# A change to a kernel

A Trainium2 kernel in raw Bass. Each change is traced through the code before it is run; then its result is given, and at the end why.

## The inputs

From the reference program:

~~~python
D_MODEL = 1024
BATCH = 1
SEQ = 256
DEPTH = 2
D_MIX = D_MODEL
HEAD_DIM = 64
M_WIDTH = D_MIX // 2
M_HEAD_DIM = 128
M_HEADS = M_WIDTH // M_HEAD_DIM
M_CHUNK = 64
CONV_W = 4
B_WIDTH = D_MIX // 4
B_HEADS = B_WIDTH // HEAD_DIM
MOBA_BLOCK = 256
MOBA_TOPK = 3
N_WIDTH = D_MIX // 4
N_HEADS = N_WIDTH // HEAD_DIM
CMP_LEN = 32
CMP_STRIDE = 16
CMP_HIDDEN = 128
SEL_BLOCK = 64
SEL_TOPK = 16
WINDOW = 512
Q_BLOCK = 64
D_FF = 4 * D_MODEL
ROPE_THETA = 500000.0
ROT_DIM = HEAD_DIM // 4
NORM_EPS = 1e-6
NEG = -1e30
BIG = 1e9
SPLITS = ((M_WIDTH,) * 4 + (M_HEADS, M_HEADS)
          + (B_WIDTH,) * 3
          + (N_WIDTH,) + (HEAD_DIM,) * 6
          + (3 * N_HEADS,))
D_IN = sum(SPLITS)
SPLIT_POINTS = tuple(int(v) for v in np.cumsum(SPLITS)[:-1])
GRID_W = 64
CTX_LEN = 256
N_MIXERS = 2
N_HEADS_2 = 8
N_KV_HEADS = 2
HEAD_DIM_2 = D_MODEL // N_HEADS_2
KV_REP = N_HEADS_2 // N_KV_HEADS
QKV_DIM = (N_HEADS_2 + 2 * N_KV_HEADS) * HEAD_DIM_2
Q_BLOCK_2 = 128
N_MOD = 6
def setup_inputs(seed=0):
    out = dict(first_inputs(seed))
    for name, value in second_inputs(seed + 1).items():
        if name != "x":
            out[name + "_2"] = value
    return out
def setup_inputs(seed=0):
    import zlib
    import numpy as np
    out = dict(_drawn_inputs(seed))
    spreads = {}
    factors = {'m_norm': 5.06,
     'moba_qk_norm': 8.0,
     'nsa_q_norm': 8.0,
     'nsa_k_norm': 8.0,
     'cmp_pe': 8.0,
     'norm_mix': 3.067,
     'ctx_2': 4.45,
     'norm1_gain_2': 8.0,
     'norm2_gain_2': 8.0,
     'q_norm_gain_2': 8.0,
     'k_norm_gain_2': 8.0,
     'attn_sinks_2': 8.0}
    for name, (base, spread) in spreads.items():
        noise = np.random.default_rng([zlib.crc32(name.encode()), seed]).standard_normal(out[name].shape)
        drawn = base * np.exp(spread * noise) if base else spread * noise
        out[name] = __import__('jax').numpy.asarray(drawn.astype(out[name].dtype))
    for name, factor in factors.items():
        out[name] = (out[name] * factor).astype(out[name].dtype)
    return out
~~~

## The kernel

This version passes the check below. Parts that the changes do not touch are left out, as marked.

~~~python
from contextlib import ExitStack
import numpy as np
import concourse.bass as bass
from concourse import mybir
P = 128
F32 = mybir.dt.float32
U32 = mybir.dt.uint32
ALU = mybir.AluOpType
ACT = mybir.ActivationFunctionType
AX = mybir.AxisListType.X
D = 1024
KT = D // P
S = 256
NT = S // P
# ... lines 15 to 19 left out
HD = 64
# ... lines 21 to 23 left out
NAT = NG * HD + 12
D_IN = NAT0 + NAT
D_FF = 4 * D
NC_CMP = S // 16 - 1
CMP_H = 128
H2, KV2, HD2 = 8, 2, 128
N_MOD = 6
PH, TOPK, NK = 8, 16, 128
# ... lines 32 to 38 stand in the diff
    parts = {}
    i = np.arange(P)
    parts["ident"] = np.eye(P)
    parts["caus"] = np.concatenate([np.zeros((P, P)), np.where(i[None, :] <= i[:, None], 0.0, NEG)], 1)
    parts["causT"] = np.where(i[:, None] <= i[None, :], 0.0, NEG)
    tq = np.arange(S).reshape(NT, P).T[:, :, None]
    seen = (np.arange(NC_CMP) * 16 + 31)[None, None, :] <= tq
    parts["cmp_add"] = np.where(seen, 0.0, NEG).reshape(P, -1)
    parts["cmp_on"] = np.where(seen, 1.0, 0.0).reshape(P, -1)
    pos = np.arange(S, dtype=np.float32)
# ... lines 49 to 52 left out
    half = HD2 // 2
    inv2 = (np.float32(10000.0) ** (-np.arange(0, half, 2, dtype=np.float32) / np.float32(half))).astype(np.float32)
    row = np.repeat(np.arange(S // 64), 64).astype(np.float32)
    col = np.tile(np.arange(64), S // 64).astype(np.float32)
    ang2 = np.concatenate([row[:, None] * inv2, col[:, None] * inv2], 1).astype(np.float32)
    parts["cos2"], parts["sin2"] = per_tile(np.cos(ang2)), per_tile(np.sin(ang2))
    near = np.abs(pos[:, None] - pos[None, :]) <= 128
    win = np.concatenate([np.where(near, 0.0, NEG), np.zeros((S, S))], 1)
# ... lines 61 to 66 left out
    parts["ones"] = np.ones((P, S))
# ... lines 68 to 74 left out
class Pace:
    def __init__(self):
        self.ends, self.bus = {}, 0.0
        self.gathered, self.gap = 0.0, GAP_US[0]
# ... lines 79 to 99 left out
    def step(self, lane, us, after, count):
        lane.clock = max(lane.clock, self.of(after)) + us
        self.ends[(id(count[0]), count[1])] = lane.clock + STEP_US
    def transfer(self, lane, us, after, count):
# ... lines 104 to 106 left out
        self.ends[(id(count[0]), count[1])] = self.bus
class Lane:
# ... lines 109 to 128 left out
    def do(self, fn, *after):
        if self.pace is not None:
            self.pace.advance(max(self.clock, self.pace.of(after)))
            self.pace.step(self, fn.__dict__.get("us", SMALL_US), after, (self.sem, self.n + 1))
        self.n += 1
        self.steps.append((fn, self.waits(after), self.sem, 1))
        return (self.sem, self.n)
    def dma(self, count, out, in_, *after, scattered=False):
        count.n += 16
        if self.pace is not None:
            self.pace.transfer(self, int(np.prod(in_.shape)) * 4 / DMA_BYTES_PER_US, after, (count.sem, count.n))
        self.steps.append((lambda e: e.dma_start(out, in_, allow_slow_non_contiguous=scattered), self.waits(after), count.sem, 16))
        return (count.sem, count.n)
    def play(self, e):
        for fn, waits, sem, by in self.steps:
# ... lines 144 to 151 left out
        self.bufs, self.free, self.i = bufs, [[] for _ in bufs], 0
    def take(self):
        i = self.i % len(self.bufs)
        self.i += 1
        free, self.free[i] = self.free[i], None
        assert free is not None, "a buffer is taken before its last reader is known"
        return i, self.bufs[i], free
    def done(self, i, *counts):
        self.free[i] = list(counts)
class Stage:
    def __init__(self, nc, sems, psum, pace=None):
        self.nc, self.sems, self.used, self.pace = nc, sems, 0, pace
        self.pe, self.dve, self.act, self.pool, self.sp = (Lane(self.sem(), pace) for _ in range(5))
        self.soft = []
        self.ps = Turns([psum[:, 2 * i:2 * i + 2, :] for i in range(4)])
# ... lines 167 to 169 left out
    def count(self):
        return Count(self.sem())
# ... lines 172 to 177 left out
    def run(self):
        with self.nc.Block() as block:
            block.sync(lambda e: self.sp.play(e))
# ... lines 181 to 185 left out
class Stream:
    def __init__(self, st, ring, plan):
        self.st, self.ring, self.plan = st, ring, plan
        self.counts = [st.count() for _ in ring]
        self.short = st.count()
        if any(len(p) > 2 for p in plan):
            st.soft.append(self.short)
        self.loaded, self.asked, self.at = [], 0, 0
        for _ in ring:
            self.load()
    def load(self, *after):
        if self.asked < len(self.plan):
            i = self.asked % len(self.ring)
            view, *parts = self.plan[self.asked]
            dst = view(self.ring[i])
            if len(parts) == 1:
                landed = self.st.sp.dma(self.counts[i], dst, parts[0], *after)
            else:
                for j, src in enumerate(parts):
                    landed = self.st.pool.dma(self.short, dst[:, j], src, *after)
            self.loaded.append((dst, landed))
            self.asked += 1
    def take(self):
        self.at += 1
        return self.loaded[self.at - 1]
    def done(self, *counts):
        self.load(*counts)
# ... lines 213 to 215 left out
def mm_group(pairs):
    def fn(e):
        last = None
        for out, terms in pairs:
            for i, (a, b) in enumerate(terms):
                last = e.matmul(out, a, b, start=(i == 0), stop=(i == len(terms) - 1))
        return last
    fn.us = sum(len(terms) * int(np.prod(terms[0][1].shape[1:])) for _, terms in pairs) * COLUMN_US
    return fn
# ... lines 225 to 236 left out
def tt(out, a, b, op):
    return timed(lambda e: e.tensor_tensor(out, a, b, op), out)
def stt(out, a, s, b, op0, op1):
    return timed(lambda e: e.scalar_tensor_tensor(out=out, in0=a, scalar=s, in1=b, op0=op0, op1=op1), out)
# ... lines 241 to 246 left out
def af(out, a, func, bias=None, scale=1.0, acc=None):
    def fn(e):
        kw = {} if acc is None else {"accum_out": acc}
        if bias is not None:
            kw["bias"] = bias
# ... lines 252 to 255 left out
def flat(ap, pattern, **kw):
    return ap.rearrange(pattern, **kw)
def wide(ap, shape, *axes):
    for a in axes:
        ap = ap.unsqueeze(a)
    return ap.to_broadcast(shape)
class Memory:
    def __init__(self, nc, ctx, prefix=""):
        self.nc, self.ctx, self.prefix = nc, ctx, prefix
    def __call__(self, name, shape, dt=F32):
        return self.ctx.enter_context(self.nc.sbuf_tensor(f"sb_{self.prefix}{name}", shape, dt))
# ... lines 267 to 269 left out
def sigmoid_of(st, out, a, *after):
    t = st.dve.do(ts(out, a, -EXP_MAX, None, ALU.max), *after)
    t = st.act.do(af(out, out, ACT.Exp, scale=-1.0), t)
    t = st.dve.do(ts(out, out, 1.0, None, ALU.add), t)
    return st.dve.do(recip(out, out), t)
def in_turn(steps, width):
    waiting, running = list(steps), []
    while waiting or running:
        while waiting and len(running) < width:
            running.append(waiting.pop(0))
        for g in list(running):
            try:
# ... lines 282 to 288 stand in the diff
    chunk = lambda w, c0, n: (lambda slot: slot[:, 0:KT * n].rearrange("p (k n) -> p k n", k=KT),
                              w.rearrange("o (k p) n -> p (o k) n", p=P)[:, :, c0:c0 + n])
    w_in, w_out, w1, w2 = at("w_in"), at("w_out"), at("w_ff1"), at("w_ff2")
    nat_w = [(NAT0 - 8, 476), (NAT0 - 8 + 476, 476), (NAT0 - 8 + 952, NAT + 8 - 952)]
    plan = [chunk(w_in, 0, 512), chunk(w_in, 512, 512), chunk(w_in, 1024, 512), chunk(w_in, 1536, 512)]
# ... lines 294 to 299 stand in the diff
              w2.rearrange("o (c f p) n -> c p (o f) n", p=P, f=4)[c]) for c in range(8)]
    hn = sb["hn"]
    hT = sb["hT"]
    arena, attn, sq, N = sb["arena"], sb["attn"], sb["sq"], sb["N"]
    QKp = attn[:, 0:2072].rearrange("p (k n) -> p k n", k=KT)
    qk = attn[:, 2072:4120].rearrange("p (k n) -> p k n", k=KT)
    W1 = attn[:, 4120:4632].rearrange("p (h n) -> p h n", h=MH)
    v_aug = attn[:, 4632:5664].rearrange("p (t h d) -> p t h d", t=NT, h=MH)
    cb = attn[:, 5664:6144]
    QN = arena[:, 0:3072].rearrange("p (t s d) -> p t s d", t=NT, d=HD)
    QT = arena[:, 3072:6144].rearrange("p (s n) -> p s n", n=S)
    og = arena[:, 6144:7168].rearrange("p (t n) -> p t n", t=NT)
    W0 = arena[:, 7168:8192].rearrange("p (h n) -> p h n", h=MH)
    uT = arena[:, :].rearrange("p (f n) -> p f n", n=S)
    sig = sq[:, 0:2048]
    rows = N[0:8, :, :].rearrange("p t n -> p (t n)")[:, 0:D]
    small = sb["small"]
    at_small = [0]
    def sm(n, rows=P):
        a = at_small[0]
        at_small[0] += n
        return small[0:rows, a:a + n]
    par = st.count()
    for r, name, n in ((0, "conv_qk", 4), (4, "norm_mix", 1), (5, "norm_ffn", 1)):
        act.dma(par, rows[r:r + n, :], at(name).rearrange("o (a n) -> (o a) n", a=1) if n == 1 else at(name).rearrange("o a n -> (o a) n"))
    act.dma(par, rows[6:7, 0:MW], at("m_norm"))
    pe_rows = sb["pe_rows"]
    act.dma(par, pe_rows[0:32, :], at("cmp_pe").rearrange("o k (j two) d -> (o k j) (two d)", two=2))
    g6 = sb["g6"]
    act.dma(par, g6[:, 0:2, :], at("moba_qk_norm").rearrange("o a d -> o (a d)").to_broadcast([P, 2 * HD]).rearrange("p (a d) -> p a d", a=2))
    act.dma(par, g6[:, 2, :], at("nsa_q_norm").to_broadcast([P, HD]))
    act.dma(par, g6[:, 3:6, :], at("nsa_k_norm").rearrange("o a d -> o (a d)").to_broadcast([P, 3 * HD]).rearrange("p (a d) -> p a d", a=3))
    cw2 = sb["cw2"]
    act.dma(par, cw2[:, :, :], at("cmp_w2").rearrange("o k h d -> h (o k) d"))
    bif = sm(2, 4)
    have_par = act.dma(par, bif, at("b_if").rearrange("o (g h) -> h (o g)", g=2), scattered=True)
    ws = Stream(st, ring, plan)
    cols = sb["cols"]
    i, ps, free = st.ps.take()
    pc = ps[:, 0, 0:64].rearrange("p (k r) -> p k r", r=8)
    t = pe.do(turned([(pc[:, k, 0:7 if k < 4 else 6], rows[0:7 if k < 4 else 6, k * P:(k + 1) * P]) for k in range(KT)]
# ... lines 341 to 343 left out
    peT = sm(32)
    have_pe = dve.do(cp(peT, ps[:, 0, 64:96]), t)
    st.ps.done(i, have_pe)
    def norm_to_T(gain_col, *after):
        ss, rs = sm(NT), sm(NT)
        a = [act.do(af(hn[:, t, :], x[:, t, :], ACT.Square, acc=ss[:, t:t + 1]), *after) for t in range(NT)]
        r = rms_scale(st, rs, ss, D, NT, C("m05")[:, 0:NT], a)
        ready = []
        for t in range(NT):
            b = dve.do(ts(hn[:, t, :], x[:, t, :], rs[:, t:t + 1], None, ALU.mult), r)
            i, ps, free = st.ps.take()
            c = pe.do(turned([(ps[:, k // 4, (k % 4) * P:(k % 4 + 1) * P], hn[:, t, k * P:(k + 1) * P]) for k in range(KT)], ident), b, free)
            d = dve.do(tt(hT[:, :, t * P:(t + 1) * P], flat(ps, "p b (k n) -> p (b k) n", k=4),
                          wide(cols[:, :, gain_col:gain_col + 1], [P, KT, P]), ALU.mult), c, have_cols)
            st.ps.done(i, d)
            ready.append(d)
# ... lines 360 to 362 left out
    for c in range(2):
        w, landed = ws.take()
        last = []
        for half in range(2):
            i, ps, free = st.ps.take()
            t = pe.do(mm_group([(ps[:, 0, b * S:(b + 1) * S],
                                 [(w[:, k, (2 * half + b) * P:(2 * half + b + 1) * P], hT[:, k, :]) for k in range(KT)])
                                for b in range(2)]), landed, ready_h, free)
            blk = 4 * c + 2 * half
            e = act.do(af(QKp[:, blk:blk + 2, 3:3 + S], ps[:, 0, :].rearrange("p (b n) -> p b n", b=2), ACT.Copy), t)
            st.ps.done(i, e)
            last.append(e)
            for b in range(blk, blk + 2):
                y = dve.do(ts(qk[:, b, :], QKp[:, b, 0:S], cols[:, b, 0:1], None, ALU.mult), e, pad0, have_cols)
                for j in range(1, 4):
                    y = dve.do(stt(qk[:, b, :], QKp[:, b, j:j + S], cols[:, b, j:j + 1], qk[:, b, :], ALU.mult, ALU.add), y)
        ws.done(t)
    qkf = qk[:, :, :].rearrange("p b n -> p (b n)")
    t = sigmoid_of(st, sig, qkf, y)
    have_qk = dve.do(tt(qkf, qkf, sig, ALU.mult), t)
    def natural(out, w, landed, c0, n, off=0):
        i, ps, free = st.ps.take()
        t = pe.do(mm_group([(ps[:, t, 0:n], [(hT[:, k, t * P:(t + 1) * P], w[:, k, c0:c0 + n]) for k in range(KT)])
                            for t in range(NT)]), landed, ready_h, free)
        return i, ps, t
    w, landed = ws.take()
    i, ps, t = natural(None, w, landed, 0, MW)
# ... lines 390 to 392 left out
    ws.done(t)
    w, landed = ws.take()
    i, ps, t = natural(None, w, landed, 0, MW)
    t2 = dve.do(ts(og[:, :, :], ps[:, :, :], -EXP_MAX, None, ALU.max), t)
    st.ps.done(i, t2)
    ws.done(t)
# ... lines 399 to 401 left out
    w, landed = ws.take()
    gi, gps, free = st.ps.take()
    gates = pe.do(mm_group([(gps[0:MH, 0, g * S:(g + 1) * S], [(w[:, k, g * MH:(g + 1) * MH], hT[:, k, :]) for k in range(KT)])
                            for g in range(2)]), landed, ready_h, free)
    i, ps, t = natural(None, w, landed, 8, 468)
    e = act.do(af(N[:, :, 0:468], ps[:, :, 0:468], ACT.Copy), t)
    st.ps.done(i, e)
    ws.done(t)
    base = 468
    for c in range(2):
        w, landed = ws.take()
        n = nat_w[c + 1][1]
        i, ps, t = natural(None, w, landed, 0, n)
        have_N = act.do(af(N[:, :, base:base + n], ps[:, :, 0:n], ACT.Copy), t)
        st.ps.done(i, have_N)
        ws.done(t)
        base += n
    hT_free = t
    rI, rF, rA, rL, rB, rC, rM, rN = (sb["sq"][0:MH, j * S:(j + 1) * S] for j in range(8))
    t = dve.do(ts(rI, gps[0:MH, 0, 0:S], bif[:, 0:1], None, ALU.add), gates)
# ... lines 422 to 431 left out
    i, ps, free = st.ps.take()
# ... lines 433 to 439 left out
    bi, bps, free = st.ps.take()
# ... lines 441 to 464 left out
        i, ps, free = st.ps.take()
# ... lines 466 to 500 left out
    for s0_, n_, g0_, gain in ((0, 4, 0, 0), (4, 4, 4, 1), (8, 4, 12, 2), (16, 4, 12, 2), (12, 2, 18, 4), (14, 2, 20, 5)):
        for tl in range(NT):
            src = sqh[:, tl, g0_:g0_ + n_, :] if n_ == 4 else sqh[:, tl, g0_:g0_ + 1, :].to_broadcast([P, 2, HD])
            slots = dve.do(tt(QN[:, tl, s0_:s0_ + n_, :], src, g6[:, gain:gain + 1, :].to_broadcast([P, n_, HD]), ALU.mult), t, have_par)
    for c in range(2):
        for tl in range(NT):
            slots = dve.do(cp(QN[:, tl, 20 + 2 * c:22 + 2 * c, :], heads[:, tl, 16 + c:17 + c, :].to_broadcast([P, 2, HD])), have_N)
# ... lines 508 to 521 left out
        i, ps, free = st.ps.take()
# ... lines 523 to 535 left out
    w, landed = ws.take()
    i, ps, free = st.ps.take()
    t = pe.do(mm_group([(ps[:, 0, 16 * c:16 * c + NC_CMP], [(w[:, c, j, :], cb5[:, c, j, :]) for j in range(16)]) for c in range(2)]), cbs, landed, free)
    hidden = t
    ws.done(t)
    gt = sm(24).rearrange("p (t g) -> p t g", t=NT)
    g1 = sigmoid_of(st, gt, N[:, :, NG * HD:NG * HD + 12], have_N)
# ... lines 543 to 546 left out
    def compression(i, ps, t):
        hid = sm(32).rearrange("p (c n) -> p c n", c=2)[:, :, 0:NC_CMP]
        sg = sm(32).rearrange("p (c n) -> p c n", c=2)[:, :, 0:NC_CMP]
# ... lines 550 to 552 left out
        t = sigmoid_of(st, sg, hid, t)
        t = dve.do(tt(hid, hid, sg, ALU.mult), t)
        yield
        i, ps, free = st.ps.take()
        t = pe.do(mm_group([(ps[0:NC_CMP, 0, c * HD:(c + 1) * HD], [(hid[:, c, :], cw2[:, c, :])]) for c in range(2)]), t, have_par, free)
# ... lines 558 to 562 left out
        kss = sm(1)[0:NC_CMP]
# ... lines 564 to 566 left out
        t = rms_scale(st, kss, kss, HD, 1, C("m05")[0:NC_CMP, 0:1], t)
        yield
        t = dve.do(stt(ksq[:, 0:HD], kcn, kss, g6[0:NC_CMP, 3, :], ALU.mult, ALU.mult), t)
        t = dve.do(cp(ksq[:, HD:2 * HD], ksq[:, 0:HD]), t)
        yield
        i, ps, free = st.ps.take()
        t = pe.do(turned([(ps[:, 0, 0:NC_CMP], ksq)], ident), t, free)
        kcT = sm(16)
# ... lines 575 to 577 left out
        i, ps, free = st.ps.take()
        sc = ps[:, :, 0:64].rearrange("p b (t j n) -> p b t j n", t=NT, j=2)
        t = pe.do(mm_group([(sc[:, h % 2, t, h // 2, 0:NC_CMP], [(QT[half_of(h), 8 + h // 2, t * P:(t + 1) * P], kcT[half_of(h), 0:NC_CMP])])
                            for t in range(NT) for h in range(4)]), t, have_QT, free)
        pcb = sm(8 * NC_CMP)
        pc5 = pcb.rearrange("p (b t j n) -> p b t j n", b=2, t=NT, j=2)
        pc3 = pcb.rearrange("p (g n) -> p g n", g=8)
        per_t = lambda name: wide(C(name).rearrange("p (t n) -> p t n", t=NT), [P, NT, 2, NC_CMP], 2)
# ... lines 586 to 588 left out
        cm, cs = sm(8), sm(8)
# ... lines 590 to 600 left out
        i, ps, free = st.ps.take()
        t = pe.do(turned([(ps[0:NC_CMP, g // 4, (g % 4) * P:(g % 4 + 1) * P], pc3[:, g, :]) for g in range(8)], ident), t, free)
        pcT = sq[0:NC_CMP, 0:1024]
        t = act.do(af(pcT.rearrange("p (b n) -> p b n", b=2), ps[0:NC_CMP, :, :], ACT.Copy), t, slots)
        st.ps.done(i, t)
        yield
        i, ps, free = st.ps.take()
        t = pe.do(mm_group([(ps[:, 0, (4 * tl + 2 * j + b) * HD:(4 * tl + 2 * j + b + 1) * HD],
                             [(pcT[:, (4 * b + 2 * tl + j) * P:(4 * b + 2 * tl + j + 1) * P], vcn)]) for b in range(2) for tl in range(NT) for j in range(2)]), t, have_vc, free)
        for tl in range(NT):
            y_done[tl] = dve.do(tt(yn(tl), ps[:, 0, tl * S:(tl + 1) * S].rearrange("p (h d) -> p h d", h=4), gate(tl, 0), ALU.mult), t, g1, hT_free)
        st.ps.done(i, *y_done)
    bufs = Turns([attn[:, 2048 * j:2048 * (j + 1)] for j in range(3)])
    bufs.free = [[roped, mixed[0], hidden] for _ in range(3)]
    stat = sm(3 * 8)
    def attend(f, q0, k0, v_of, t):
        while bufs.free[bufs.i % len(bufs.bufs)] is None:
            yield
        nk = P * (t + 1)
        bi, buf, bfree = bufs.take()
        tmp = sq[:, 1024 + S * bi:1024 + S * (bi + 1)].rearrange("p (h d) -> p h d", h=4)
        sc, pT = buf[:, 0:4 * nk].rearrange("p (h n) -> p h n", h=4), buf[:, 1024:1024 + 4 * nk]
        mx, den = stat[:, 8 * bi:8 * bi + 4], stat[:, 8 * bi + 4:8 * bi + 8]
        i, ps, free = st.ps.take()
        s_of = flat(ps, "p b (h n) -> p (b h) n", h=2)[:, :, 0:nk]
        a = pe.do(mm_group([(s_of[:, 2 * (h % 2) + h // 2, :], [(QT[half_of(h), q0 + h // 2, t * P:(t + 1) * P], QT[half_of(h), k0(h), 0:nk])])
                            for h in range(4)]), have_QT, free)
        a = dve.do(tt(sc, s_of, wide(C("caus")[:, S - nk:S], [P, 4, nk], 1), ALU.add), a, bfree)
        st.ps.done(i, a)
        a = dve.do(red(mx, sc, ALU.max, negate=True), a)
        yield
        for g in range(4):
            h = 2 * (g % 2) + g // 2
            b = act.do(af(sc[:, g, :], sc[:, g, :], ACT.Exp, bias=mx[:, g:g + 1], acc=den[:, h:h + 1]), a, bfree)
        yield
        r = dve.do(recip(den, den), b)
        i, ps, free = st.ps.take()
        c = pe.do(turned([(ps[:, j // 4, (j % 4) * P:(j % 4 + 1) * P], sc[:, j // (t + 1), (j % (t + 1)) * P:(j % (t + 1) + 1) * P])
                          for j in range(4 * (t + 1))], ident), b, free)
        c2 = act.do(af(pT.rearrange("p (b n) -> p b n", n=512), ps[:, 0:t + 1, :], ACT.Copy), c, bfree)
        st.ps.done(i, c2)
        yield
        while f > 0 and y_done[t] is None:
            yield
        i, ps, free = st.ps.take()
        d = pe.do(mm_group([(ps[:, 0, h * HD:(h + 1) * HD],
                             [(pT[:, ((2 * (h % 2) + h // 2) * (t + 1) + kt) * P:((2 * (h % 2) + h // 2) * (t + 1) + kt + 1) * P], heads[:, kt, v_of(h), :]) for kt in range(t + 1)])
                            for h in range(4)]), c2, free)
        o = ps[:, 0, 0:S].rearrange("p (h d) -> p h d", h=4)
        if f == 0:
            e = dve.do(tt(mix[:, t, 512:768].rearrange("p (h d) -> p h d", h=4), o, wide(den, [P, 4, HD], 2), ALU.mult), d, r, hT_free)
        else:
            e = dve.do(tt(tmp, o, wide(den, [P, 4, HD], 2), ALU.mult), d, r, bfree)
            g = dve.do(tt(tmp, tmp, gate(t, f), ALU.mult), e, g1)
            y_done[t] = dve.do(tt(yn(t), yn(t), tmp, ALU.add), g, y_done[t])
            mixed.append(y_done[t])
# ... lines 657 to 664 stand in the diff
        c = pe.do(turned([(ps[:, k // 4, (k % 4) * P:(k % 4 + 1) * P], mix[:, t, k * P:(k + 1) * P]) for k in range(KT)], ident), mixed, free)
        d = dve.do(tt(hT[:, 0:4, t * P:(t + 1) * P], ps[:, 0, :].rearrange("p (k n) -> p k n", k=4),
                      wide(cols[:, 0:4, 6:7], [P, 4, P]), ALU.mult), c)
        d2 = act.do(af(hT[:, 4:8, t * P:(t + 1) * P], ps[:, 1, :].rearrange("p (k n) -> p k n", k=4), ACT.Copy), c)
        st.ps.done(i, d, d2)
        ready += [d, d2]
    ready_h = ready
    for c in range(2):
        w, landed = ws.take()
        i, ps, t = natural(None, w, landed, 0, 512)
        ws.done(t)
# ... lines 676 to 678 left out
    st.pace.gap = GAP_US[1]
# ... lines 680 to 682 left out
    for c in range(8):
        w, landed = ws.take()
        i, ps, free = st.ps.take()
        t = pe.do(mm_group([(ps[:, b // 2, (b % 2) * S:(b % 2 + 1) * S],
                             [(w[:, k, b * P:(b + 1) * P], hT[:, k, :]) for k in range(KT)]) for b in range(4)]), landed, ready_h, free)
        ws.done(t)
# ... lines 689 to 693 left out
        squared.append(b)
    (i0, p0, f0), (i1, p1, f1) = st.ps.take(), st.ps.take()
    acc = (p0, p1)
    for c in range(8):
        w, landed = ws.take()
# ... lines 699 to 705 left out
        fn.us = 4 * NT * D * COLUMN_US
        t = pe.do(fn, squared[c], landed, f0, f1)
        ws.done(t)
    for tl in range(NT):
        xv = x[:, tl, :].rearrange("p (b n) -> p b n", b=2)
        fin = dve.do(tt(xv, xv, acc[tl][:, :, :], ALU.add), t)
    return fin
def attention_block(st, sb, A, C, xs, kept, layer, part):
    pe, dve, act, pool, sp = st.pe, st.dve, st.act, st.pool, st.sp
    context, latents, last = part == "context", part == "latents", part == "last"
    ident, sel = C("ident"), C("sel").rearrange("p (h m) -> p h m", h=4)
# ... lines 717 to 723 stand in the diff
    h_tiles = [0, 1, 2, 3] if last else q_tiles
    mod, H, hT, Y, QT, bufs, small = sb["mod"], sb["H"], sb["hT2"], sb["Y"], sb["QT2"], sb["bufs"], sb["small2"]
    used = [0]
    def sm(n):
        used[0] += n
        return small[:, used[0] - n:used[0]]
    par = st.count()
    crow, gains, qkg, sub, sink = sb["crow"], sb["gains"], sb["qkg"], sb["sub"], sb["sink"]
    act.dma(par, crow[:, 0, :], A["c_2"].rearrange("o (k p) -> (o k) p", p=P))
    act.dma(par, crow[:, 1, :], A["c_ctx_2"].rearrange("(k p) -> k p", p=P))
    for j, name in enumerate(("norm1_gain_2", "norm2_gain_2")):
        act.dma(par, gains[:, j, :], A[name][layer:layer + 1, :].to_broadcast([P, D]))
    for j, name in enumerate(("q_norm_gain_2", "k_norm_gain_2")):
        act.dma(par, qkg[:, j, :], A[name][layer:layer + 1, :].to_broadcast([P, HD2]))
    act.dma(par, sink[:, :], A["attn_sinks_2"][0:1, :].to_broadcast([P, H2]))
    have = act.dma(par, sub[:, 0:2, :], A["peer_sub_keys_2"][layer].rearrange("a k d -> k a d"))
    bias = Turns([(b, st.count()) for b in (sb["brow"][:, j, :] for j in range(3))])
    ws = Stream(st, sb["ring"], plan)
# ... lines 742 to 765 stand in the diff
            bi, (brow, count), bfree = bias.take()
            b = act.dma(count, brow, A["ada_b_2"][layer:layer + 1, (first + c) * 512:(first + c + 1) * 512].to_broadcast([2, 512]), bfree, *after)
            i, ps, free = st.ps.take()
            t = pe.do(mm_group([(ps[0:2, 0, :], [(c_of[:, :, k], w[:, k, :]) for k in range(KT)])]), landed, have_c, free)
            ws.done(t)
            mi, (mrow, kept_count), mfree = mrows.take()
            e = dve.do(tt(mrow, ps[0:2, 0, :], brow, ALU.add), t, b, mfree, *after)
            st.ps.done(i, e)
            bias.done(bi, e)
# ... lines 775 to 781 stand in the diff
                for v in kinds:
                    e = dve.do(stt(dst[:, v, :], ps[:, v, :], 1.0, gains[:, norm_gain, (c % 2) * 512:(c % 2 + 1) * 512], ALU.add, ALU.mult), t, have, *after)
                made.append(e)
            else:
                e = act.do(af(dst[:, kinds[0]:kinds[-1] + 1, :], ps[:, kinds[0]:kinds[-1] + 1, :], ACT.Copy), t, *after)
                made.append(e)
            st.ps.done(i, e)
    def norm_modulate(tiles, *after):
        ss, rs = sm(4), sm(4)
        a = [act.do(af(H[:, g, :], xs[g], ACT.Square, acc=ss[:, j:j + 1]), *after) for j, g in enumerate(tiles)]
        n = len(tiles)
        r = rms_scale(st, rs[:, 0:n], ss[:, 0:n], D, n, C("m05")[:, 0:n], a)
        ready = []
        for j, g in enumerate(tiles):
            t = dve.do(stt(H[:, g, :], xs[g], rs[:, j:j + 1], mod[:, g // 2, 1, :], ALU.mult, ALU.mult), r, made)
            t = dve.do(tt(H[:, g, :], H[:, g, :], mod[:, g // 2, 0, :], ALU.add), t)
            ready.append(transpose_H(g, t))
        return ready
    def transpose_H(g, *after):
        i, ps, free = st.ps.take()
        t = pe.do(turned([(ps[:, k // 4, (k % 4) * P:(k % 4 + 1) * P], H[:, g, k * P:(k + 1) * P]) for k in range(KT)], ident), *after, free)
# ... lines 803 to 805 left out
    def project(w, landed, tiles, after):
        i, ps, free = st.ps.take()
        t = pe.do(mm_group([(ps[:, j, :], [(hT[:, k, g * P:(g + 1) * P], w[:, k, :]) for k in range(KT)])
                            for j, g in enumerate(tiles)]), landed, after, free)
        return i, ps, t
    made = []
    joined = None
    if latents:
# ... lines 814 to 826 stand in the diff
    for c in range(3):
        w, landed = ws.take()
        for g in (0, 2):
            if g not in (q_tiles if c < 2 else h_tiles):
                continue
            i, ps, t = project(w, landed, (g, g + 1), ready)
            e = act.do(af(Y[:, g:g + 2, c * 512:(c + 1) * 512], ps[:, :, :], ACT.Copy), t)
            st.ps.done(i, e)
            have_Y.append(e)
        ws.done(t)
    rs = sm(40)
    nq = len(q_tiles)
    parts = [(0, H2, q_tiles, 0, rs[:, 0:8 * nq]), (H2, KV2, h_tiles, 1, rs[:, 32:32 + 2 * len(h_tiles)])]
    normed = []
    for h0, nh, tiles, gain, r in parts:
        for j, g in enumerate(tiles):
            y = Y[:, g, h0 * HD2:(h0 + nh) * HD2]
            scr = QT[:, :].rearrange("p h n -> p (h n)")[:, 0:nh * HD2]
            t = dve.do(tt(scr, y, y, ALU.mult), have_Y, normed, rows_spilled)
            t = dve.do(red(r[:, j * nh:(j + 1) * nh], scr.rearrange("p (h d) -> p h d", d=HD2), ALU.add), t)
            normed = [t]
        t = rms_scale(st, r, r, HD2, len(tiles) * nh, C("m05")[:, 0:len(tiles) * nh], t)
        if h0 == 0:
            t = dve.do(ts(r, r, HD2 ** -0.5, None, ALU.mult), t)
        for j, g in enumerate(tiles):
            y = Y[:, g, h0 * HD2:(h0 + nh) * HD2].rearrange("p (h d) -> p h d", d=HD2)
            a = dve.do(tt(y, y, wide(r[:, j * nh:(j + 1) * nh], [P, nh, HD2], 2), ALU.mult), t)
            a = dve.do(tt(y, y, qkg[:, gain:gain + 1, :].to_broadcast([P, nh, HD2]), ALU.mult), a, have)
            normed.append(a)
    tmp = bufs[:, 0:2560].rearrange("p (j h a d) -> p j h a d", j=4, h=10, a=2)
    u = None
    for g in (0, 1) if not context else ():
        y = Y[:, g, 0:10 * HD2].rearrange("p (h a b d) -> p h a b d", h=10, a=2, b=2)
        for a in range(2):
            y1, y2 = y[:, :, a, 0, :], y[:, :, a, 1, :]
            tab = lambda name: wide(C(name)[:, g * 64 + a * 32:g * 64 + a * 32 + 32], [P, 10, 32], 1)
# ... lines 863 to 870 left out
    have_QT = [have_kv] if latents else []
    for hp in range(5):
        tiles = q_tiles if hp < 4 else h_tiles
        cols = slice(tiles[0] * P, (tiles[-1] + 1) * P)
        i, ps, free = st.ps.take()
        t = pe.do(turned([(ps[:, j, g * P:(g + 1) * P], Y[:, g, (2 * hp + j) * HD2:(2 * hp + j + 1) * HD2]) for j in range(2) for g in tiles], ident),
# ... lines 877 to 879 left out
        have_QT.append(t)
    if context:
        act.dma(spill, kept["kT"].rearrange("p (h n) -> p h n", h=KV2), QT[:, H2:H2 + KV2, 2 * P:4 * P], t)
        kv_spilled = act.dma(spill, kept["v"].rearrange("p (t n) -> p t n", t=2), Y[:, 2:4, (H2 + KV2) * HD2:(H2 + 2 * KV2) * HD2], have_Y)
    pbufs = Turns([(bufs[:, 1536 * j:1536 * j + 512], bufs[:, 1536 * j + 512:1536 * j + 1024], bufs[:, 1536 * j + 1024:1536 * j + 1536], j) for j in range(2)]
                  + [(sb["bufs3"][:, 0:512], sb["bufs3"][:, 512:1024], sb["bufs3"][:, 1024:1536], 2)])
    pbufs.free = [[u], [u], []]
    stat = sm(12)
    done = {g: [] for g in q_tiles}
    def head(g, h):
# ... lines 890 to 893 left out
        i, ps, free = st.ps.take()
        a = pe.do(mm_group([(ps[:, 0, 0:nk], [(QT[:, h, g * P:(g + 1) * P], QT[:, H2 + h // 4, lo:4 * P])])]), have_QT, free)
        src = ps[:, 0, 0:nk]
        if last:
            a = dve.do(tt(sc, src, C("win")[:, g * 512:(g + 1) * 512], ALU.add), a, bfree)
# ... lines 899 to 901 left out
        if last:
            a = dve.do(stt(mx, sink[:, h:h + 1], -1.0, mx, ALU.mult, ALU.min), a, have)
        b = act.do(af(pr[:, 0:nk], src, ACT.Exp, bias=mx, acc=den), a, bfree)
# ... lines 905 to 907 left out
        if last:
            s_ = act.do(af(ex, sink[:, h:h + 1], ACT.Exp, bias=mx), a)
# ... lines 910 to 913 left out
        i, ps, free = st.ps.take()
# ... lines 915 to 918 left out
        i, ps, free = st.ps.take()
        d = pe.do(mm_group([(ps[:, 0, 0:HD2], [(pT[:, k * P:(k + 1) * P], Y[:, k + lo // P, (H2 + KV2 + h // 4) * HD2:(H2 + KV2 + h // 4 + 1) * HD2])
                                               for k in range(nk // P)])]), c, free)
        e = dve.do(ts(H[:, g, h * HD2:(h + 1) * HD2], ps[:, 0, 0:HD2], den, None, ALU.mult), d, r, ready)
        st.ps.done(i, e)
        pbufs.done(bi, e)
        done[g].append(e)
        yield
    in_turn([head(g, h) for g in q_tiles for h in range(H2)], 3)
# ... lines 928 to 930 left out
    prod.free = [all_done, all_done]
    res = []
    for c in range(2):
        w, landed = ws.take()
        for g in q_tiles[::2]:
            i, ps, t = project(w, landed, (g, g + 1), ready)
            bi, buf, bfree = prod.take()
            gate = mod[:, g // 2, 2:3, c * 512:(c + 1) * 512].to_broadcast([P, 2, 512])
            e = dve.do(tt(buf, ps[:, :, :], gate, ALU.mult), t, made, bfree)
# ... lines 940 to 944 left out
            res.append(e)
        ws.done(t)
    made = []
    modulation(6, 1, [1] if context else [0], res, joined)
    ready = norm_modulate(q_tiles, res)
    SC = sb["SC"]
    n, first = len(q_tiles) * P, q_tiles[0]
    rt = sb["rt"]
    def first_routes():
        for f_ in range(2 if not context else 0):
            yield from routing_steps(st, rt, C, SC[:, f_, :], (dve.sem, dve.n), rt["idx"][:, f_, :], rt["g"][:, f_, :])
    routes = first_routes()
    qb = Turns([sb["bufs3"][:, 0:512], sb["bufs3"][:, 512:1024], sb["bufs3"][:, 1024:1536]])
    qb.free = [all_done] * 3
    for c in range(4):
        w, landed = ws.take()
# ... lines 961 to 979 left out
    mods_spilled = [(count.sem, count.n) for _, count in mrows.bufs]
# ... lines 981 to 991 left out
def routing_steps(queue, rt, C, scores, after, idx, g):
# ... lines 993 to 1026 left out
    made = dve.do(stt(idx, pick[:, 0, :], float(NK), pick[:, 1, :], ALU.mult, ALU.add), t)
# ... lines 1028 to 1052 left out
        for fn, waits, sem, by in self.steps:
# ... lines 1054 to 1082 left out
def context_experts(st, ex, A, C, kept, l):
    dve, act, pool, sp, rt = st.dve, st.act, st.pool, st.sp, ex["rt"]
    H, PO, SC = ex["H"], ex["PO"], ex["SC"].rearrange("p (h n) -> p h n", h=PH)
    u_tab, v_tab = (A[n].rearrange("l e d -> (l e) d") for n in ("peer_u_2", "peer_v_2"))
    slots = Turns([(ring, st.count()) for ring in ex["ring"]])
    st.soft += [c for _, c in slots.bufs]
    par = st.count()
    at = lambda name: kept[name][bass.DynSlice(l, 1)].rearrange("o p n -> (o p) n")
    act.dma(par, H, at("H"))
    have = act.dma(par, SC, at("SC"))
# ... lines 1093 to 1097 left out
    def gather(tab, f, k, use):
        i, (buf, count), free = slots.take()
        after = [routed[f], free]
# ... lines 1101 to 1104 left out
        pace.transfer(pool, P * D * 4 / DMA_BYTES_PER_US, after, (count.sem, count.n))
        pool.steps.append((gather_row(buf, tab, idx(f), k, 0), pool.waits(after), count.sem, 16))
        landed = (count.sem, count.n)
# ... lines 1108 to 1110 left out
        waiting.append(used())
        while len(waiting) > len(slots.bufs) - 3:
# ... lines 1113 to 1136 left out
    waiting.append(weigh(0))
    for f in range(PH):
# ... lines 1139 to 1149 left out
        if f + 1 < PH:
            waiting.append(weigh(f + 1))
# ... lines 1152 to 1154 left out
    t = sp.dma(out, at("PO"), PO, (dve.sem, dve.n))
    sp.do(lambda e: e.nop(), t)
def first_dots(st, sb, A, layer):
    rt, ring = sb["rt"], sb["gring"]
    u_tab = A["peer_u_2"].rearrange("l e d -> (l e) d")
    for k in range(TOPK):
# ... lines 1161 to 1163 left out
        st.pool.steps.append((gather_row(ring[:, k, :], u_tab, rt["idx"][:, 0, :], k, layer), [], c.sem, 16))
    st.dve.do(lambda e: e.memset(sb["psum"][:, 0:2, :], 0.0))
    for k in range(TOPK):
        st.dve.do(dot_with(ring[:, k, :], lambda: sb["H"][:, 0, :], rt["dots"][:, k:k + 1]), (st.soft[k].sem, 16))
def experts(nc, st, sb, A, C, layer, tiles):
    rt, ring, H, PO, SC = sb["rt"], sb["gring"], sb["H"], sb["PO"], sb["SC"]
    u_tab, v_tab = (A[n].rearrange("l e d -> (l e) d") for n in ("peer_u_2", "peer_v_2"))
    st.dve, st.act, st.pe, st.pool = (LoopLane(x.sem) for x in (st.dve, st.act, st.pe, st.pool))
# ... lines 1172 to 1178 left out
    at_tile = lambda buf, g: buf[:, bass.DynSlice(cur[g], 1), :].rearrange("p o n -> p (o n)")
# ... lines 1180 to 1188 left out
    for part in range(2):
# ... lines 1190 to 1192 left out
            before = lambda lane, n: (lane.sem, ALL, "before") if n is None else (lane.sem, size[id(lane)] + n, "before")
# ... lines 1194 to 1198 left out
        kept = dve.do(cp(v_idx, idx), before(dve, None))
        t = weights(st, rt, g, before(dve, None))
        have_w = dve.do(tt(rt["diag"], wide(C("ident"), [P, TOPK, P], 1), wide(rt["w"], [P, TOPK, P], 2), ALU.mult), t, before(pe, TOPK))
        tile = "g_before" if part == 0 else "g"
        taken = dve.do((lambda q: lambda e: e.tensor_tensor(as_acc(at_tile(PO, q)), as_acc(at_tile(PO, q)), acc, ALU.add))(tile), before(pe, TOPK))
        staged = act.do((lambda q: lambda e: e.copy(rt["scores"], SC[:, bass.DynSlice(cur[q], 1), :].rearrange("p o n -> p (o n)")))(f"f_routed{part}"),
                        before(dve, None))
        made = routing(st, rt, C, rt["scores"], staged, idx, g)
        route_step = made[1] - start[id(dve)]
        dot0 = dve.n - start[id(dve)]
        tile = "g" if part == 0 else "g_after"
        for k in range(TOPK):
            dve.do(dot_with(u_slot[k % NS], (lambda q: lambda: at_tile(H, q))(tile), rt["dots"][:, k:k + 1]),
# ... lines 1212 to 1215 left out
        for k in range(TOPK):
            dotted = before(dve, dot0 + k + NS + 1) if k < NS else here(dve, dot0 + k - NS + 1)
            added = before(pe, k + NS + 1) if k < NS else here(pe, k - NS + 1)
            for fn, count, after in (
                (gather_row(u_slot[k % NS], u_tab, next_idx, k, layer), u_in[k % NS], [before(dve, route_step), dotted]),
                (gather_row(v_slot[k % NS], v_tab, v_idx, k, layer), v_in[k % NS], [kept, added]),
            ):
                count.n += 16
                pool.steps.append((fn, pool.waits(after), count.sem, 16))
# ... lines 1225 to 1268 left out
def second_block_memory(mem, x, psum):
    sb = {"psum": psum}
    for name, shape in (("mod", [P, 2, 3, D]), ("H", [P, 4, D]), ("gring", [P, TOPK, D]), ("scores", [P, 11264]),
                        ("work", [P, 4608]), ("xc", [P, NT, D]), ("small2", [P, 128]), ("gains", [P, 2, D]),
                        ("crow", [8, 2, P]), ("qkg", [P, 2, HD2]), ("sub", [P, 4, P]), ("sink", [P, H2])):
        sb[name] = mem(name, shape)
    gflat = flat(sb["gring"][:, :, :], "p k n -> p (k n)")
    sb["ring"] = [gflat[:, 4096 * i:4096 * (i + 1)] for i in range(3)]
    sb["hT2"] = gflat[:, 12288:16384].rearrange("p (k n) -> p k n", k=KT)
# ... lines 1278 to 1285 left out
    sb["mrow"] = big[0:2, at + 1536:at + 2560].rearrange("p (j n) -> p j n", j=2)
    sb["bufs"], sb["bufs3"] = work[:, 0:3072], work[:, 3072:4608]
    sb["PO"] = work[:, 0:2 * D].rearrange("p (g n) -> p g n", g=NT)
    rt = routing_buffers(routes)
    rt["diag"] = flat(sb["gains"][:, :, :], "p a n -> p (a n)").rearrange("p (k n) -> p k n", k=TOPK)
    rt["scores"] = routes[:, ROUTE_COLS:ROUTE_COLS + 2 * NK]
    rt["v_idx"] = routes[:, ROUTE_COLS + 2 * NK:].rearrange("p (a k) -> p a k", a=2).bitcast(U32)
    sb["rt"] = rt
    return sb, [x[:, 0, :], x[:, 1, :], sb["xc"][:, 0, :], sb["xc"][:, 1, :]]
def build(nc, A, out, upto=99):
    with ExitStack() as ctx:
        mem = Memory(nc, ctx)
        sems = [ctx.enter_context(nc.semaphore(f"count{i}")) for i in range(44)]
        psum = ctx.enter_context(nc.psum_tensor("psum", [P, 8, 512], F32))
# ... lines 1300 to 1310 stand in the diff
            t = st.act.dma(c, sb["xc"][:, :, :], A["ctx_2"].rearrange("o (t p) d -> p (o t) d", p=P))
            st.sp.do(lambda e: e.nop(), t)
            st.run()
            st = Stage(nc, sems, psum)
            loaded = st.sp.dma(st.count(), x[:, :, :], A["x"].rearrange("o (t p) d -> p (o t) d", p=P))
            attention_block(st, sb, A, C, xs, kept, 0, "context")
            st.sp.do(lambda e: e.nop(), loaded)
            st.run()
        with ExitStack() as block_memory:
            m1 = Memory(nc, block_memory)
            sb = {}
            for name, shape in (("hn", [P, NT, D]), ("hT", [P, KT, S]), ("arena", [P, 8192]), ("N", [P, NT, NAT]), ("sq", [P, NT * NG * HD]),
                                ("attn", [P, 6144]), ("small", [P, 640]), ("pe_rows", [32, P]), ("g6", [P, 6, HD]),
                                ("cw2", [P, 2, HD]), ("cols", [P, KT, 8]), ("kv", [16, 4 * HD])):
                sb[name] = m1(name, shape)
            ring = [m1(f"ring{i}", [P, 4096]) for i in range(2)]
            ex = {name: m1(f"ex_{name}", [P, n])[:, :] for name, n in (("H", D), ("PO", D), ("SC", PH * 2 * NK))}
            ex["ring"] = [m1(f"ex_ring{i}", [P, D])[:, :] for i in range(8)]
            ex["rt"] = routing_buffers(m1("ex_route", [P, ROUTE_COLS]))
# ... lines 1330 to 1336 stand in the diff
            st = Stage(nc, sems, psum)
            c = st.count()
            t = st.sp.dma(c, out.rearrange("o (t p) d -> p (o t) d", p=P), x[:, :, :])
            st.sp.do(lambda e: e.nop(), t)
            st.run()
# ... lines 1342 to 1347 stand in the diff
                st.run()
                if upto == 2 + 2 * layer:
                    break
                st = Stage(nc, sems, psum)
                first_dots(st, sb, A, layer)
                st.run()
                experts(nc, Stage(nc, sems, psum), sb, A, C, layer, NT)
                st = Stage(nc, sems, psum)
                for g in range(NT):
                    t = st.dve.do(tt(sb["PO"][:, g, :], sb["PO"][:, g, :], sb["mod"][:, 0, 2, :], ALU.mult))
                    t = st.dve.do(tt(xs[g], xs[g], sb["PO"][:, g, :], ALU.add), t)
                st.run()
                if upto == 3 + 2 * layer:
                    break
            st = Stage(nc, sems, psum)
            c = st.count()
            t = st.sp.dma(c, out.rearrange("o (t p) d -> p (o t) d", p=P), x[:, :, :])
            if upto < 99:
                t = st.sp.dma(c, A["dbg"].rearrange("(t p) d -> p t d", p=P), sb["xc"][:, :, :])
            st.sp.do(lambda e: e.nop(), t)
            st.run()
INPUTS = ["x", "w_in", "b_if", "conv_qk", "m_norm", "moba_qk_norm", "nsa_q_norm", "nsa_k_norm", "cmp_pe", "cmp_w1", "cmp_w2", "w_out",
          "norm_mix", "norm_ffn", "w_ff1", "w_ff2", "c_2", "ctx_2", "c_ctx_2", "ada_w_2", "ada_b_2", "norm1_gain_2", "norm2_gain_2",
          "w_qkv_2", "q_norm_gain_2", "k_norm_gain_2", "w_o_2", "attn_sinks_2", "peer_w_q_2", "peer_sub_keys_2", "peer_u_2", "peer_v_2"]
def kernel(**inputs):
# ... lines 1373 to 1377 left out
    A = {name: nc.dram_tensor(f"in_{name}", a.shape, F32, kind="ExternalInput").ap() for name, a in arrays.items()}
    out = nc.dram_tensor("out", (1, S, D), F32, kind="ExternalOutput").ap()
    build(nc, A, out)
    r = run_bass_kernel_spmd(nc, [{f"in_{name}": a for name, a in arrays.items()}], core_ids=[0])
    return r.results[0]["out"]
~~~

## The check

Each version is built for the chip and then run in the instruction-level simulator with its race detector on. The run must end, and the outputs must be finite and agree with the reference within bounds. A version can fail by a data race, a semaphore race, a deadlock, NaN or inf, wrong values, a read of memory that it has not written, or a refusal by the build. The simulator fills memory that was never written with NaN and refuses most reads of bytes that still belong to an earlier tile.

## Change 1, to the kernel above

~~~diff
--- before.py
+++ after.py
@@ -32,7 +32,7 @@
 NE = NK * NK
 COLUMN_US, RECIP_US, SMALL_US, STEP_US = 4 / 2400, 1 / 240, 0.1, 0.1
 DMA_BYTES_PER_US, DMA_START_US, DMA_LATENCY_US, GATHER_START_US = 3.6e5, 0.1, 2.0, 1.0
-GAP_US = [2.4, 1.7]
+GAP_US = [1.8, 1.7]
 GELU_C = 2.0 * float(np.sqrt(2.0 / np.pi))
 CONST_COLS = {}
 def constant_table():
@@ -282,7 +282,7 @@
                 next(g)
             except StopIteration:
                 running.remove(g)
-def first_block(st, sb, A, C, x, ring, l):
+def first_block(st, sb, A, C, x, cvec, kept, ring, l):
     pe, dve, act, pool, sp = st.pe, st.dve, st.act, st.pool, st.sp
     at = lambda name: A[name][bass.DynSlice(l, 1)]
     ident = C("ident")
@@ -294,6 +294,9 @@
     plan += [chunk(w_in, a, n) for a, n in nat_w]
     plan += [(lambda slot: slot[:, :].rearrange("p (c j h) -> p c j h", c=2, j=16),
               *(at("cmp_w1").rearrange("o c (j q) h -> c q (o j) h", q=P)[c] for c in range(2)))]
+    half_of_mod = lambda a, pattern: a.rearrange(pattern, l=2, c=6)[bass.DynSlice(l, 1)]
+    ada = half_of_mod(A["ada_w_2"][1].rearrange("(k p) m -> p k m", p=P), "p k (l c n) -> l c p k n")
+    plan += [(lambda slot: slot[:, :].rearrange("p (k n) -> p k n", k=KT), ada[:, c].rearrange("o p k n -> p (o k) n")) for c in range(6)]
     plan += [chunk(w_out, 512 * c, 512) for c in range(2)]
     plan += [chunk(w1, 512 * c, 512) for c in range(8)]
     plan += [(lambda slot: slot[:, :].rearrange("p (f n) -> p f n", f=4),
@@ -657,8 +660,24 @@
         st.ps.done(i, e)
         bufs.done(bi, e, y_done[t] if f else None)
         mixed.append(e)
+    def modulation_rows():
+        cv = cvec[:, :].rearrange("p (v k) -> p v k", v=2)
+        bias, row = sq[0:2, 1792:2304], sq[0:2, 2304:2816]
+        come, gone = st.count(), st.count()
+        e = out = None
+        for c in range(6):
+            w, landed = ws.take()
+            b = act.dma(come, bias, half_of_mod(A["ada_b_2"][1:2], "o (l c n) -> l c o n")[:, c].rearrange("a o n -> (a o) n").to_broadcast([2, 512]), slots, e)
+            i, ps, free = st.ps.take()
+            t = pe.do(mm_group([(ps[0:2, 0, :], [(cv[:, :, k], w[:, k, :]) for k in range(KT)])]), landed, free)
+            ws.done(t)
+            e = dve.do(tt(row, ps[0:2, 0, :], bias, ALU.add), t, b, out, slots)
+            st.ps.done(i, e)
+            out = act.dma(gone, half_of_mod(kept["mod1"], "v (l c n) -> l c v n")[:, c].rearrange("a v n -> (a v) n"), row, e)
+            yield
+        sp.do(lambda e: e.nop(), out)
     kinds = ((0, lambda h: 2 + h // 2, lambda h: 8 + h), (4, lambda h: 6, lambda h: 19), (4, lambda h: 7, lambda h: 21))
-    in_turn([compression(i, ps, t)] + [attend(f, *kind, t) for f, kind in enumerate(kinds) for t in range(NT)], 4)
+    in_turn([compression(i, ps, t), modulation_rows()] + [attend(f, *kind, t) for f, kind in enumerate(kinds) for t in range(NT)], 5)
     ready = []
     for t in range(NT):
         i, ps, free = st.ps.take()
@@ -717,7 +736,7 @@
     chunk = lambda w, c: (lambda slot: slot[:, :].rearrange("p (k n) -> p k n", k=KT),
                           w.rearrange("(k p) n -> p k n", p=P)[:, :, c * 512:(c + 1) * 512])
     ada, wqkv, wo, wq = A["ada_w_2"][layer], A["w_qkv_2"][layer], A["w_o_2"][layer], A["peer_w_q_2"][layer]
-    ada_chunks = [chunk(ada, c) for c in range(12)] if not latents else []
+    ada_chunks = [chunk(ada, c) for c in range(12)] if context else []
     plan = ada_chunks[:6] + [chunk(wqkv, c) for c in range(3)] + [chunk(wo, c) for c in range(2)]
     plan += ada_chunks[6:] + [chunk(wq, c) for c in range(4)]
     q_tiles = [2, 3] if context else [0, 1]
@@ -742,24 +761,28 @@
     i, ps, free = st.ps.take()
     t = pe.do(turned([(ps[:, 0, 8 * v:8 * v + 8], crow[:, v, :]) for v in range(2)]
                      + [(ps[:, 0, P * (a + 1):P * (a + 2)], sub[:, a, :]) for a in range(2)], ident), have, free)
-    cT = sm(16)
+    cT = sb["cvec"][:, :]
     e = dve.do(cp(cT, ps[:, 0, 0:16]), t)
     have_sub = dve.do(cp(sub[:, 2:4, :].rearrange("p a n -> p (a n)"), ps[:, 0, P:3 * P]), t)
     st.ps.done(i, have_sub)
     sg = sm(16)
-    t = sigmoid_of(st, sg, cT, e)
-    have_c = dve.do(tt(cT, cT, sg, ALU.mult), t)
+    if context:
+        t = sigmoid_of(st, sg, cT, e)
+        have_c = dve.do(tt(cT, cT, sg, ALU.mult), t)
     c_of = cT.rearrange("p (v k) -> p v k", v=2)
     mrows = Turns([(sb["mrow"][:, j, :], st.count()) for j in range(2)])
     spill = st.count()
     spilled, kv_spilled = None, None
     def modulation(first, norm_gain, kinds, *after):
         nonlocal spilled
-        if latents:
-            for j in range(3):
-                t = act.dma(par, mod[:, 0, j, :], kept["mod"][0:1, first // 2 + j, :].to_broadcast([P, D]), *after)
-            made.append(dve.do(stt(mod[:, 0, 1, :], mod[:, 0, 1, :], 1.0, gains[:, norm_gain, :], ALU.add, ALU.mult), t, have))
-            made.append(t)
+        if not context:
+            come = st.count()
+            rows = kept[f"mod{layer}"].rearrange("v (j n) -> v j n", j=N_MOD)
+            for v in kinds:
+                for j in range(3):
+                    t = act.dma(come, mod[:, v, j, :], rows[v:v + 1, first // 2 + j, :].to_broadcast([P, D]), *after)
+            for v in kinds:
+                made.append(dve.do(stt(mod[:, v, 1, :], mod[:, v, 1, :], 1.0, gains[:, norm_gain, :], ALU.add, ALU.mult), t, have))
             return
         for c in range(6):
             w, landed = ws.take()
@@ -775,7 +798,7 @@
             i, ps, free = st.ps.take()
             t = pe.do(mm_group([(ps[:, v, :], [(sel[0:2, v, :], mrow)]) for v in kinds]), e, free)
             if context:
-                spilled = act.dma(kept_count, kept["mod"][:, (first + c) // 2, (c % 2) * 512:(c % 2 + 1) * 512], mrow, e)
+                spilled = act.dma(kept_count, kept["mod0"][:, (first + c) * 512:(first + c + 1) * 512], mrow, e)
             mrows.done(mi, t, spilled)
             dst = mod[:, :, c // 2, (c % 2) * 512:(c % 2 + 1) * 512]
             if c // 2 == 1:
@@ -814,13 +837,13 @@
         back = st.count()
         for src, dst in ((kept["xc"], sb["xc"][:, :, :]), (kept["PO"], H[:, 2:4, :])):
             act.dma(back, dst, src.rearrange("t p n -> p t n"))
-        t = act.dma(back, mod[:, 1, 2, :], kept["mod"][1:2, 5, :].to_broadcast([P, D]))
+        t = act.dma(back, mod[:, 1, 2, :], kept["mod0"][1:2, 5 * D:6 * D].to_broadcast([P, D]))
         act.dma(back, QT[:, H2:H2 + KV2, 2 * P:4 * P], kept["kT"].rearrange("p (h n) -> p h n", h=KV2))
         have_kv = act.dma(back, Y[:, 2:4, (H2 + KV2) * HD2:(H2 + 2 * KV2) * HD2], kept["v"].rearrange("p (t n) -> p t n", t=2))
         for j in range(2):
             t = dve.do(tt(H[:, 2 + j, :], H[:, 2 + j, :], mod[:, 1, 2, :], ALU.mult), t, have_kv)
             joined = dve.do(tt(xs[2 + j], xs[2 + j], H[:, 2 + j, :], ALU.add), t)
-    modulation(0, 0, [1] if context else [0, 1])
+    modulation(0, 0, [1] if context else [0] if latents else [0, 1])
     rows_spilled = [(count.sem, count.n) for _, count in mrows.bufs if context]
     ready = norm_modulate(h_tiles)
     have_Y = []
@@ -1300,11 +1323,13 @@
         consts = mem("consts", [P, CONSTS.shape[1]])
         C = lambda name: consts[:, CONST_COLS[name][0]:CONST_COLS[name][0] + CONST_COLS[name][1]]
         x = mem("x", [P, NT, D])
+        cvec = mem("cvec", [P, 2 * KT])
         kept = {name: nc.dram_tensor(f"kept_{name}", shape, F32).ap() for name, shape in (
-            ("mod", (2, N_MOD, D)), ("kT", (P, KV2 * S)), ("v", (P, 2 * KV2 * HD2)), ("H", (2, P, D)), ("xc", (2, P, D)),
+            ("mod0", (2, N_MOD * D)), ("mod1", (2, N_MOD * D)), ("kT", (P, KV2 * S)), ("v", (P, 2 * KV2 * HD2)), ("H", (2, P, D)), ("xc", (2, P, D)),
             ("SC", (2, P, PH * 2 * NK)), ("PO", (2, P, D)))}
         with ExitStack() as block_memory:
             sb, xs = second_block_memory(Memory(nc, block_memory, "c_"), x, psum)
+            sb["cvec"] = cvec
             st = Stage(nc, sems, psum)
             c = st.count()
             t = st.sp.dma(c, consts[:, :], A["consts"])
@@ -1330,7 +1355,7 @@
             with nc.Fori(0, DEPTH) as l:
                 st = Stage(nc, sems, psum, Pace())
                 st.pace.put_beside(context_experts(st, ex, A, C, kept, l))
-                first_block(st, sb, A, C, x, ring, l)
+                first_block(st, sb, A, C, x, cvec, kept, ring, l)
                 st.pace.advance(float("inf"))
                 st.run()
         if upto == 1:
@@ -1342,6 +1367,7 @@
             return
         with ExitStack() as block_memory:
             sb, xs = second_block_memory(Memory(nc, block_memory, "l_"), x, psum)
+            sb["cvec"] = cvec
             for layer in range(DEPTH):
                 st = Stage(nc, sems, psum)
                 attention_block(st, sb, A, C, xs, kept, layer, "last" if layer == DEPTH - 1 else "latents")
~~~

### Trace

1. The diff by hunk.
- `GAP_US[0]` goes from 2.4 to 1.8.
- `first_block` gains `cvec, kept`, and its plan gains six `ada` chunks between `cmp_w1` and `w_out`.
- `modulation_rows` is new. It uses `sq[0:2,1792:2816]`, the counts `come` and `gone`, one PSUM pair per trip, and DRAM `mod1`. `in_turn` width goes from 4 to 5.
- `ada_chunks` now exist only for `context`.
- `cT` moves to `sb["cvec"]`, and the silu runs only under `context`.
- `modulation` outside `context` reads `kept[f"mod{layer}"]` through a new `come`.
- Spill and read-back use `mod0` as a flat (2, 6144) tensor.
- `latents` passes kinds `[0]`.
- `cvec` [128,16] is allocated outside the blocks. `kept` gets `mod0` and `mod1`.

2. `GAP_US` only feeds `Pace`, which decides where the companion's gathers are interleaved. Waits are attached by count, so another interleaving keeps them.

3. Do the stream takes match the plan? Entries 0 to 3 are qk/v/o, 4 to 6 are `nat_w`, and 7 is `cmp_w1`, taken before `in_turn` (`hidden = t`, `ws.done(t)`). Entries 8 to 13 are the six ada chunks and 14 onward is `w_out`. `modulation_rows` takes exactly six and no other generator calls `ws.take()`. With two ring slots, ada uses 0,1,0,1,0,1, and `w_out` begins on slot 0. Each `ws.done(t)` issues the next load after the PE read of that slot, so one DMA per slot count is in flight. The order agrees.

4. Shapes. `ada_w_2[1]` becomes [128,8,6144], rearranged to [2,6,128,8,512]. `DynSlice(l,1)` and `[:, c]` leave [1,128,8,512], and `p (o k) n` gives [128,8,512], matching a slot of 4096. Merging a size-one `o` whose stride does not match already occurs in `cmp_w1` (`c q (o j) h`), so the form is one the builder accepts. The bias is [1,6,1,512], then [1,512], broadcast to [2,512]. `mod1` gives [2,512]. Iteration l covers columns 3072·l + 512·c, so l=0 ends at 3071 and l=1 at 6143. Both halves are filled.

5. Do the `sq` bytes collide? `B_WIDTH` and `N_WIDTH` are 256, so NG = (768+256+384)/64 = 22 and `sq` has 2·22·64 = 2816 columns. Bias takes 1792:2304 and row takes 2304:2816, ending exactly at the edge. `tmp` for bi 0..2 covers 1024:1792, and `pcT` covers 0:1024. The old contents there (`rN` at 1792:2048, then `sqh`) are last seen in the `QN` multiplies. `slots` names a later DVE instruction, and both the bias DMA and the `row` write carry `slots`. VectorE is strict FIFO, so that count covers the earlier reads too. Any `sq` use in the left-out feed-forward lines is unseen.

6. The `come` and `gone` counts, as semaphore values. Trip 0: bias DMA takes `come` to 16, `e` waits for 16, and `out` takes `gone` to 16. Trip 1: the bias DMA waits `e`, so the old bias has been read and 16 already met; `e` waits `come` 32 and `out` 16 before rewriting `row`. Trip 5: `come` 96, `gone` 80 awaited by `e`, then 96 awaited by `sp.do(nop, out)`. Could two DMAs in flight share a count and satisfy a wait early, as the Trainium skill warns for DMA semaphores? Each next DMA is behind the DVE instruction that awaited the former, so only one is ever in flight.

7. The product. lhsT `cv[:, :, k]` is [128,2], rhs is [128,512], and the output is one full bank on partitions 0:2. Take and `done` lie between two yields, so no pair is taken with unknown readers; `free` protects reuse against ScalarE or VectorE still reading. Every dependency was generated earlier on its lane, including the SP nop behind `out`, so the queues form no cycle.

8. Generation progress at width 5. Initially compression, modulation and three attends run, with three buffers. Once modulation ends a fourth attend may start; it yields while `bufs.free` is None. Attends with f>0 hold buffers until `y_done[t]`, which compression sets without needing a buffer. f=0 attends need neither. Progress holds.

9. Who writes `cvec` before the loop? The context stage copies 16 PSUM columns (8v+k) and multiplies by the sigmoid there. That stage ends before the loop's stages start, and the tensor lives in the outer memory. Later stages overwrite it with raw values, but `c_of` is then read by nobody, since only the `context` branch reaches the matmul and `have_c`.

10. `mod0` and `mod1`. Context calls `modulation(0,…)` and `modulation(6,…)`, storing twelve 512-column pieces of `mrow`, both rows. Reading `v (j n)` at `first // 2 + j` gives rows 0..2 and 3..5, the same chunk order as `dst` by `c // 2`. The gate of context is columns 5D:6D, equal to the old row 5. `mod1` is complete after both loop trips, with the final DMA awaited by SP inside each stage.

11. The removed `made.append(t)`: is the shift or gate now unordered? The count `come` totals 48 or 96, and the `stt` waits the last value, so all planes have landed. The shift and gate readers are VectorE instructions that come after the `stt`, hence behind that wait. For the second call, the DMA carries `res`, the gate readers, and the norm reads are earlier on VectorE. With kinds `[0]` in `latents`, only tiles 0 and 1 are normalised, and `mod[:, 1, 2]` used for `joined` is untouched. `last` loads both rows for tiles 0..3, then only row 0 for the queries.

12. The `last` plan no longer holds ada chunks and `modulation` no longer takes any, so `wqkv` comes first in both. SBUF growth is 64 bytes per partition; the constant table is partly left out, so a total cannot be formed. Semaphores grow by two per affected stage, far from 44 on the printed counts.

13. Weighing: no fault was found. The riskiest new access is the bias and row scratch at the end of `sq`, closed by `slots`, `e` and `out` in the waits and by `sp.do(lambda e: e.nop(), out)`. Remaining doubt lies in left-out lines and in the dynamic slice of a rearranged dimension. The forecast is a pass.

Verdict before the run: it passes the check (chance of passing: 85 in 100).

### Result

The version passed the check.

## Why change 1 passed

A near version failed with a semaphore race:

~~~text
SemaphoreRace: PE (I-5898) waits for semaphore $105 count5 >= 128, which can be met by Activation (I-5356) (incremented it to 16), Activation (I-5357) (incremented it to 32), Activation (I-5358) (incremented it to 48), Activation (I-5359) (incremented it to 64), Activation (I-5360) (incremented it to 80), Activation (I-5361) (incremented it to 96), Activation (I-5362) (incremented it to 112), Activation (I-5363) (incremented it to 128) and also by Activation (I-5359) (incremented it to 64), Activation (I-5360) (incremented it to 80), Activation (I-5361) (incremented it to 96), Activation (I-5362) (incremented it to 112), Activation (I-5363) (incremented it to 128), Activation (I-5369) (incre [cut]
~~~

From that version to this one:

~~~diff
--- before.py
+++ after.py
@@ -777,8 +777,9 @@
         nonlocal spilled
         if not context:
+            come = st.count()
             rows = kept[f"mod{layer}"].rearrange("v (j n) -> v j n", j=N_MOD)
             for v in kinds:
                 for j in range(3):
-                    t = act.dma(par, mod[:, v, j, :], rows[v:v + 1, first // 2 + j, :].to_broadcast([P, D]), *after)
+                    t = act.dma(come, mod[:, v, j, :], rows[v:v + 1, first // 2 + j, :].to_broadcast([P, D]), *after)
             for v in kinds:
                 made.append(dve.do(stt(mod[:, v, 1, :], mod[:, v, 1, :], 1.0, gains[:, norm_gain, :], ALU.add, ALU.mult), t, have))
~~~

The easiest place to break was the Activation queue outside `context`. `par` is the first count after the five lanes, so it is `count5`. Eight DMAs (`crow` twice, `gains` twice, `qkg` twice, `sink`, `sub`) bring it to 128, which is `have`, awaited by PE before the first transposes.

In the kernel before the change, `latents` also put its `mod` loads on `par`. They sat behind the `Exp` of `sigmoid_of` on the Activation queue, and that `Exp` waited through VectorE for those PE transposes. This change moves the sigmoid under `if context`. With an empty `*after` in the first call, nothing then holds the `mod` loads back until PE has passed 128.

The near version still used `par` there. Its message says PE's `count5 >= 128` can be met by I-5356 to I-5363, or by a set that leaves out early ones and takes in I-5369. The five ids between match the five `back` DMAs, so I-5369 is likely the first `mod` load of `latents`.

`come = st.count()` gives each call its own count, so `par` ends at 128 and only its eight loads can meet the wait. The message shows the rule, and the Trainium skill's DMA page warns of it: DMAs in flight on one semaphore can fill each other's count before the earlier data has landed. A chip run of the near version: not run.

The trace in hindsight. The forecast was right, but no step reached the decisive risk. Step 11 came nearest: it showed that `come` totals 48 or 96 and that the last value covers all planes, yet did not ask what sharing `par` would do. Step 9 considered only the values in `cvec` and did not list the Activation wait that leaves with the sigmoid.

Step 8 is false in "f=0 attends need neither": every `attend`, f=0 included, calls `bufs.take()`; only the `y_done` wait is limited to f>0.

Step 13 named the `sq` scratch as riskiest; the near run points to the `mod` loads. Step 12 left the space total open, and step 13 the rearranged dynamic slice; the pass settles both for the build and simulator.

To carry over. When a compute instruction is made conditional on a queue that also issues DMAs, list which later DMAs it was holding back. If those DMAs share a semaphore with an earlier wait for a smaller count, check that a wait or a separate count still keeps them from meeting it.
